# A change to a kernel

A Trainium2 kernel in Tile. Each change is traced through the code before it is run; then its result is given, and at the end why.

## The inputs

From the reference program:

~~~python
D_MODEL = 1024
BATCH = 1
SEQ = 1024
DEPTH = 2
N_MIXERS = 2
N_A_LAYERS = (DEPTH + 1) // 2
N_B_LAYERS = DEPTH // 2
RMS_EPS = 1e-6
LRU_WIDTH = D_MODEL
LRU_HEADS = 4
LRU_BLOCK = LRU_WIDTH // LRU_HEADS
CONV_WIDTH = 4
LRU_C = 8.0
RWKV_HEAD = 64
RWKV_HEADS = D_MODEL // RWKV_HEAD
DECAY_LORA = 64
AAA_LORA = 64
GATE_LORA = 128
RWKV_GN_EPS = 64e-5
MEM_LEN = 256
MEM_HEADS = 4
MEM_HEAD_DIM = D_MODEL // MEM_HEADS
D_FF = 4 * D_MODEL
kernel_name = "hybrid_rglru_rwkv7_memxattn"
~~~

The reference program's inputs, by name, type and shape:

~~~text
x: float32 [1, 1024, 1024]
mem: float32 [1, 256, 1024]
ln_gains: float32 [2, 6, 1024]
mem_norm: float32 [1024]
a_conv_w: float32 [1, 4, 1024]
a_conv_b: float32 [1, 1024]
a_w_in: float32 [1, 1024, 2048]
a_b_in: float32 [1, 2048]
a_gate_w: float32 [1, 2, 4, 256, 256]
a_gate_b: float32 [1, 2, 4, 256]
a_lambda: float32 [1, 1024]
a_w_out: float32 [1, 1024, 1024]
a_b_out: float32 [1, 1024]
b_mu: float32 [1, 6, 1024]
b_w_rkv: float32 [1, 3, 1024, 1024]
b_w0: float32 [1, 1024]
b_w1: float32 [1, 1024, 64]
b_w2: float32 [1, 64, 1024]
b_a0: float32 [1, 1024]
b_a1: float32 [1, 1024, 64]
b_a2: float32 [1, 64, 1024]
b_g1: float32 [1, 1024, 128]
b_g2: float32 [1, 128, 1024]
b_k_k: float32 [1, 1024]
b_k_a: float32 [1, 1024]
b_r_k: float32 [1, 16, 64]
b_gn_g: float32 [1, 1024]
b_gn_b: float32 [1, 1024]
b_w_o: float32 [1, 1024, 1024]
c_w_q: float32 [2, 1024, 1024]
c_w_kv: float32 [2, 1024, 2048]
c_w_o: float32 [2, 1024, 1024]
m_w_up: float32 [2, 1024, 4096]
m_w_down: float32 [2, 4096, 1024]
~~~

## The kernel

This version passes the check below. Parts that the changes do not touch are left out, as marked.

~~~python
from contextlib import ExitStack, contextmanager
import concourse.bass as bass
import concourse.tile as tile
from concourse import mybir
from concourse.masks import make_identity
F32 = mybir.dt.float32
F32R = mybir.dt.float32r
AF = mybir.ActivationFunctionType
ALU = mybir.AluOpType
AX = mybir.AxisListType
PSUM = bass.MemoryType.PSUM
DRAM = bass.MemoryType.DRAM
BUFS = {"u": 45}
LATE = 12
FETCH = (0, 2)
HALVES = 6
START = (1, 2, 2)
UP = (2, 2)
DOWN = (2, 2)
DSUMS = {"t1": ((0, 0), (0, 1), (0, 0)), "t2": ((0, 0), (1, 1), (0, 0)),
         "t3": ((0, 1), (1, 1), (0, 1)), "t4": ((1, 0), (1, 0), (0, 0))}
ROOM = {"w": 2}
MAKE = (4, 5)
D = 1024
KT = 8
EPS = 1e-6
class Nothing:
    def __getattr__(self, name):
        return self
    def __getitem__(self, key):
        return self
    def __call__(self, *a, **k):
        return self
    def __iter__(self):
        return iter([self, self])
class Net:
    def __init__(self, ctx, tc, I, plan=None):
# ... lines 38 to 45 left out
        self.I = I
# ... lines 47 to 52 left out
        self.cpool = ctx.enter_context(tc.tile_pool(name="cp", bufs=1))
        self.up = ctx.enter_context(tc.tile_pool(name="up", bufs=1))
        self.zp = ctx.enter_context(tc.tile_pool(name="zp", bufs=1))
        self.sp = ctx.enter_context(tc.tile_pool(name="sp", bufs=24))
        self.stack_a = self.stack_b = None
        self.psum_layout("pairs")
        self.dp = ctx.enter_context(tc.tile_pool(name="dp", bufs=1, space=DRAM))
# ... lines 60 to 70 left out
    def pin(self, ins):
        return self.tc.keep_in_program_order(ins)
    @contextmanager
    def behind(self):
        with ExitStack() as stack:
            if not self.rec:
                last = {i.engine: i for i in self.nc.cur_bb.bb.instructions}
                for i in last.values():
                    stack.enter_context(self.tc.issue_after(i))
            yield
    @contextmanager
    def line(self, name):
        with ExitStack() as stack:
            if not self.rec:
                last = self.lines.setdefault(name, {})
                for i in last.values():
                    stack.enter_context(self.tc.issue_after(i))
                given = self.nc.cur_bb.bb.instructions
                n = len(given)
            yield
            if not self.rec:
                for i in given[n:]:
                    last[i.engine] = i
    def nm(self, s):
        self.n += 1
        return f"{s}{self.n}"
    def const(self, shape, name):
        return self.cpool.tile(shape, F32, name=name, tag=name)
    def unit(self, dt=F32, tag="u"):
        return self.up.tile([128, 1024], dt, name=self.nm(tag), tag=tag, bufs=BUFS[tag])
    def half_big(self, shape, dt=F32):
        return self.zp.tile([128] + shape, dt, name=self.nm("z"), tag="z", bufs=2)
    def big(self, shape=(8, 512)):
        return [self.half_big(list(shape)) for _ in range(2)]
    def small(self, n=4):
        return self.sp.tile([128, 4], F32, name=self.nm("s"), tag="s")[:, :n]
    def psum_layout(self, kind):
# ... lines 108 to 110 left out
        def pool(stack, bufs):
            return stack.enter_context(self.tc.tile_pool(name=self.nm("pm"), bufs=bufs, space=PSUM))
# ... lines 113 to 121 left out
    def psum(self):
        return self.pp.tile([128, 1024], F32, name=self.nm("p"), tag="p")
    def bank(self, n=0):
        if self.rec:
            return Nothing()
        return self.pqs[n % len(self.pqs)].tile([128, 512], F32, name=self.nm("q"), tag="q")
    def dram(self, shape, dt=F32):
        n = self.nm("d")
        return self.dp.tile(shape, dt, name=n, tag=n)
    def cols(self):
        nc, I = self.nc, self.I
# ... lines 133 to 136 left out
        def add(name, ap, n):
            nonlocal pos
            rows.append((ap.rearrange("a (k p) -> (a k) p", p=128), pos, n * 8))
            self.coli[name] = pos
            pos += n * 8
# ... lines 142 to 157 left out
    def cols_fill(self, queue, upto):
        nc = self.nc
        t = self.unit()
        start = self.col_rows[0][1]
        o = 0
        while self.col_rows and self.col_rows[0][1] + self.col_rows[0][2] <= upto:
            ap, pos, n = self.col_rows.pop(0)
            queue.dma_start(t[o:o + n, 0:128], ap)
            o += n
        p = self.part()
        nc.tensor.transpose(p[:, :o], t[:o, 0:128], self.ident[:o, :o])
        nc.vector.tensor_copy(self.colt[:, start:start + o], p[:, :o])
    def col(self, name, k):
        i = self.coli[name] + k
        return self.colt[:, i:i + 1]
    def colv(self, name, n=8):
        i = self.coli[name]
        return self.colt[:, i:i + n]
    def bcast(self, row):
        t = self.unit()
        self.nc.sync.dma_start(t, row.partition_broadcast(128))
        return t
    def split(self, src, h=None, l=None, view=None, eng=None):
        h = self.unit(F32R) if h is None else h
        l = self.unit(F32R) if l is None else l
        hv, lv = (h, l) if view is None else (view(h), view(l))
        self.nc.scalar.copy(hv, src)
        (eng or self.nc.vector).tensor_tensor(lv, src, hv, ALU.subtract)
        return h, l
# ... lines 187 to 209 left out
    def take(self, desc):
        if self.rec:
            self.plan.append(desc)
            return Nothing(), Nothing()
        i = self.taken
        assert self.plan[i][0] == desc[0], (self.plan[i], desc)
        self.taken += 1
        self.fetch(i)
        return self.parts.pop(i)
    def fetch(self, i):
        if self.rec:
            return
        while self.within(i, self.loaded, self.depth + self.ahead):
            self.raws[self.loaded] = self.load(self.plan[self.loaded])
            self.loaded += 1
            self.advance(i)
        self.advance(i)
    def within(self, i, j, room):
        return j < len(self.plan) and sum(ROOM.get(e[0], 1) for e in self.plan[i + 1:j + 1]) <= room
    def advance(self, i):
        while self.split_done < self.loaded and self.within(i, self.split_done, self.depth):
            j = self.split_done
            raw = self.raws.pop(j)
            kind = self.plan[j][0]
            if kind == "w":
                self.parts[j] = raw, self.split(raw[0])
            else:
                self.parts[j] = self.split(raw)
            self.split_done += 1
    def part(self):
        return self.bank() if self.pqs else self.psum()[:, 0:512]
    def halves(self):
        if self.pqs:
            return [self.bank(n) for n in range(2)]
        p = self.psum()
        return [p[:, 0:512], p[:, 512:1024]]
    def wf(self, w, f):
        return self.take(("f", w[:, f * 128:f * 128 + 128]))
    def wk(self, rows):
        return self.take(("k", rows if isinstance(rows, list) else [rows]))
    def mm3(self, o, a, b, first, last, **kw):
        ah, al = a
        bh, bl = b
        mm = self.nc.tensor.matmul
        mm(o, ah, bh, start=first, stop=False, **kw)
        mm(o, ah, bl, start=False, stop=False, **kw)
        mm(o, al, bh, start=False, stop=last, **kw)
    def rstd(self, src, junk, n=D, eps=EPS, ss=None):
        nc = self.nc
        if ss is None:
            ss = self.small(1)
            nc.scalar.activation(junk, src, AF.Square, accum_out=ss)
        v = self.small(1)
        nc.gpsimd.tensor_scalar(v, ss, 1.0 / n, eps, ALU.mult, ALU.add)
        r = self.small(1)
        nc.gpsimd.tensor_tensor(r, v, self.nhalf[:, :1], ALU.pow)
        return r
    def prenorm_tile(self, x):
        o = self.unit()
        r = self.rstd(x, o)
        self.nc.vector.tensor_scalar(o, x, r, None, ALU.mult)
        return o
    def half(self, n=512, tiles=None):
        m = 1024 // n
        c = KT // m
        tiles = [self.unit(F32R) for _ in range(2 * c)] if tiles is None else tiles
        h, l = tiles[:c], tiles[c:]
        at = lambda t, k: t[k // m][:, (k % m) * n:(k % m) * n + n]
        return [(at(h, k), at(l, k)) for k in range(KT)]
# ... lines 279 to 319 left out
        def parts(name, ts, big=False):
            if big:
                z = self.half_big([4, 1024], F32R)
                st = [z[:, i, :] for i in range(4)]
            else:
                st = [self.unit(F32R) for _ in range(4)]
            for i, t in enumerate(ts):
                self.split(t, st[i], st[2 + i])
            at = lambda o, k: st[o + k // 2][:, (k % 2) * 512:(k % 2) * 512 + 512]
            B[name] = [(at(0, k), at(2, k)) for k in range(4)]
# ... lines 330 to 337 left out
        def sums(name, to, x, y):
            if name == "t2":
                to.extend(self.unit() for _ in range(2))
            for o, m, n in zip(to, x, y):
                nc.vector.tensor_tensor(o, m, n, ALU.subtract)
            parts(name, to)
# ... lines 344 to 374 left out
    def make(self, w, i):
        if i >= len(MAKE):
            self.depth, self.ahead = 2, 0
            self.fetch(self.taken - 1)
            return
        self.depth, self.ahead = 0, 2
        two, first = self.take(("w", w, i))
        self.made[i] = two, first, self.combine_w(two, first)
    def product(self, o, a, b, first, last):
        h, l = a
        for k in range(4):
            ks = slice(k * 128, k * 128 + 128)
            self.mm3(o, (h[:, ks], l[:, ks]), b[k], first and k == 0, last and k == 3, skip_group_check=True)
    def cphase(self, w, n, B, func, evac, then=None, ahead=2):
# ... lines 389 to 407 left out
        def finish(i):
            x, c0, c1, two, first = st[i]
            st[i] = x, [], c0, c1, self.made.pop(i)[2] if i in self.made else self.combine_w(two, first)
        def p6(x, y, c0, c1, A, at):
            self.product(x, A["s2"], B["t2"], False, False)
            nc.scalar.copy(c0[:, b], x)
        def p5(x, y, c0, c1, A, at):
            y.append(self.bank(1 if at < ahead else place(at)))
            self.product(y[0], A["s1"], B["t1"], True, False)
            nc.scalar.copy(c1[:, b], y[0])
        def p7(x, y, c0, c1, A, at):
            self.product(x, A["s3"], B["t3"], False, False)
            nc.vector.tensor_add(c1[:, b], c1[:, b], x)
        def p3(x, y, c0, c1, A, at):
            self.product(y[0], A["s4"], B["b22"], False, True)
            nc.vector.tensor_add(c0[:, b], c0[:, b], y[0])
        def p4(x, y, c0, c1, A, at):
            self.product(x, A["a22"], B["t4"], False, True)
            nc.scalar.activation(c1[:, a], x, func or AF.Copy)
        def end(i):
            c0, c1 = st.pop(i)[2:4]
            if func is not None:
                nc.scalar.activation(c0, c0, func)
                nc.scalar.activation(c1[:, b], c1[:, b], func)
            behind.append(evac(i, c0, c1))
        behind = []
        def rest():
            while behind:
                behind.pop(0)()
        def narrow(i):
            if i >= n - 2:
                self.depth, self.ahead = 2 * (n - 1 - i), 0
        def together(two, mid=lambda: None, late=lambda: None, third=None):
# ... lines 441 to 461 left out
        def second_half():
            self.psum_layout("banks")
            self.catch_up()
# ... lines 465 to 495 left out
    def tile_of(self, z):
        return lambda tt: z[tt // 4][:, :, (tt % 4) * 128:(tt % 4) * 128 + 128]
    def tphase(self, rows, z, post, mid=None):
        zs = {}
        def zsplit(tt):
            if tt < 8:
                zs[tt] = self.split(z(tt), view=lambda t: t.rearrange("p (k t) -> p k t", t=128))
# ... lines 503 to 518 left out
    def catch_up(self):
        while self.later:
            self.later.pop(0)()
# ... lines 522 to 527 left out
        def turn(xs, hf):
            if combine:
                return self.combine_in(xs, hf, nextg, xt)
            xt.append(self.transpose_in(xs, nextg, None if raw is None else (lambda k: raw[hf][:, k, :]),
                                        copies=range(0, KT, 1 + hf)))
        todo, held = {}, {}
        def fetch(tt):
            if tt < 8 and tt not in held:
                held[tt] = self.unit()
                nc.sync.dma_start(held[tt], xsrc[tt * 128:tt * 128 + 128, :])
# ... lines 538 to 558 left out
                def third():
                    nc.vector.tensor_scalar(o, x, rn, None, ALU.mult)
                    st["xs"].append(o)
                    if tt % 4 == 3:
                        self.later.append(lambda xs=st["xs"]: turn(xs, tt // 4))
                        st["xs"] = []
                todo[tt, 2] = third
            todo[tt, 1] = second
        def post(tt, src, ss=None):
            self.catch_up()
            first(tt, src, ss)
            for t, n in ((tt - 1, 1), (tt - 2, 2)) + (((tt, 1), (tt - 1, 2), (tt, 2)) if tt == 7 or mlp and tt == 3 else ()):
                if (t, n) in todo:
                    todo.pop((t, n))()
        return post, xt
    def head(self, x, g, raw=None, beside=(0, 0)):
        xt = []
        ts = [self.unit() for _ in range(8)]
        for i, t in enumerate(ts):
            self.nc.sync.dma_start(t, x[i * 128:i * 128 + 128, :])
        for hf in range(2):
            xs = [self.prenorm_tile(t) for t in ts[hf * 4:hf * 4 + 4]]
            self.memkv(0, beside[hf])
            xt.append(self.transpose_in(xs, g, None if raw is None else (lambda k: raw[hf][:, k, :])))
        return xt
    def lncol(self, layer, i):
        return self.coli["ln"] + (layer * 6 + i) * 8
# ... lines 586 to 601 left out
        nc, I = self.nc, self.I
# ... lines 603 to 607 left out
        def u_head(hd):
            def evac(f, p):
                k = f - 8
                u = self.unit()
                nc.scalar.activation(u, p, AF.Identity, bias=self.col("b_in", f))
                c = self.unit()
                cw = lambda tap: self.col("conv_w", tap * 8 + k)
                nc.vector.tensor_scalar(c, u, cw(3), self.col("conv_b", k), ALU.mult, ALU.add)
                for s in (1, 2, 3):
                    nc.vector.scalar_tensor_tensor(c[:, s:], u[:, :1024 - s], cw(3 - s), c[:, s:], ALU.mult, ALU.add)
                conv[k] = (c, *self.split(c))
            self.fphase(w_in, [8 + 2 * hd, 9 + 2 * hd], xt, evac)
# ... lines 620 to 652 left out
        def y_tiles(fs):
            def evac(f, p):
                y = self.unit()
                nc.scalar.activation(y, p, AF.Gelu_apprx_tanh, bias=self.col("b_in", f))
                ys[f] = y
            self.fphase(w_in, fs, xt, evac)
        def mix(f):
            y, h = ys.pop(f), hs.pop(f)
            for hf in range(2):
                s = slice(hf * 512, hf * 512 + 512)
                nc.vector.tensor_mul(z[hf][:, f, :], y[:, s], h[:, s])
# ... lines 664 to 672 left out
        def post_b(tt, p):
            t = self.unit()
            nc.vector.tensor_add(t, p, bb)
            post(tt, t)
# ... lines 677 to 679 left out
    def memory(self):
        nc, I = self.nc, self.I
        ts = self.mem
        self.mtd = self.dram([4, 128, 1024])
        self.kvd = [self.dram([8, 128, 512]) for _ in range(2)]
        self.kv_done = [0, 0]
        self.kv_store = None
        tiles = [self.unit(F32R) for _ in range(4)]
        self.mt = self.half(256, tiles)
        self.transpose_in([self.prenorm_tile(t) for t in ts], self.coli["mem_norm"], dst=self.mt)
        self.mt_tiles = tiles
    def memory_out(self):
        for i, t in enumerate(self.mt_tiles):
            self.pin(self.nc.sync.dma_start(self.mtd[i], t.bitcast(F32)))
    def memory_again(self):
        tiles = [self.unit(F32R) for _ in range(4)]
        for i, t in enumerate(tiles):
            self.nc.gpsimd.dma_start(t, self.mtd[i])
        self.mt = self.half(256, tiles)
# ... lines 699 to 724 left out
    def kv_flush(self):
        if self.kv_store is not None:
            d, t = self.kv_store
            self.pin(self.nc.sync.dma_start(d, t[:, 0:512]))
            self.kv_store = None
# ... lines 730 to 744 left out
    def xattn(self, layer, xt, post, mid):
        nc, I = self.nc, self.I
        q, kv = {}, []
        def evac(i, c0, c1):
            def rest():
                for j, c in enumerate((c0, c1)):
                    q[2 * i + j] = self.split(c)
                if i == 2:
                    kv.extend(self.kv_load(layer))
                    kv[0][0] = self.split(kv[0][0])
            return rest
# ... lines 756 to 796 left out
        def flip(e):
            h, l = self.unit(F32R), self.unit(F32R)
            for mt, p in enumerate(self.halves()):
                s = slice(mt * 512, mt * 512 + 512)
                for i in range(4):
                    nc.tensor.transpose(p[:, i * 128:i * 128 + 128],
                                        e[:, i * 256 + mt * 128:i * 256 + mt * 128 + 128], self.ident)
                self.split(p, h[:, s], l[:, s])
            return h, l
        def values(hd, hf, pt):
            ph, pl = pt
            for j, p in enumerate(self.halves()):
                c = slice(hd * 256 + j * 128, hd * 256 + j * 128 + 128)
                for mt in range(2):
                    s = slice(mt * 512, mt * 512 + 512)
                    vh, vl = vt[mt]
                    self.mm3(p, (vh[:, c], vl[:, c]), (ph[:, s], pl[:, s]), mt == 0, mt == 1)
                nc.scalar.copy(z[hf][:, 2 * hd + j, :], p)
        steps = [(hd, hf) for hd in range(4) for hf in range(2)]
# ... lines 816 to 831 left out
    def mlp(self, layer, xt, raw, post, late=None):
        nc, I = self.nc, self.I
# ... lines 834 to 842 left out
            def sums():
                r11, r21 = [half(c0)[:, e] for e in range(2)]
                r12, r22 = [half(c1)[:, e] for e in range(2)]
                st = [self.unit() for _ in range(2)]
                s1, s2, s3, s4 = [half(t)[:, e] for t in st for e in range(2)]
                tt = nc.gpsimd.tensor_tensor
                tt(s1, r21, r22, ALU.add)
                tt(s2, s1, r11, ALU.subtract)
                nc.gpsimd.dma_start(to[:, 3:5], half(st[0]))
                tt(s3, r11, r21, ALU.subtract)
                tt(s4, r12, s2, ALU.subtract)
                nc.gpsimd.dma_start(to[:, 5:7], half(st[1]))
            return sums
        self.depth, self.ahead = UP
        left, right = slice(0, 512), slice(512, 1024)
        steps = (("p1", 0, "b11", "x", True, False, ((0, left, True),)),
                 ("p2", 1, "b21", "z", True, True, ((0, left, False),)),
                 ("p5", 3, "t1", "y", True, False, ((1, right, True),)),
                 ("p6", 4, "t2", "x", False, False, ((0, right, True),)),
                 ("p3", 6, "b22", "y", False, True, ((0, right, False),)),
                 ("p7", 5, "t3", "x", False, False, ((1, right, False),)),
                 ("p4", 2, "t4", "x", False, True, ((1, left, True),)))
        seq = [(g, *s) for g in range(4) for s in steps]
        rows, blocks, ops = {}, {}, {}
        def weights(g):
            v = down[g * 1024:g * 1024 + 1024, :].rearrange("(j e p) (n c) -> e n p j c", e=2, p=128, n=2)
            f = rows[g] = {}
            for e, n in ((0, 0), (1, 0), (0, 1), (1, 1)):
                f[e, n] = [self.unit() for _ in range(2)]
                for i, t in enumerate(f[e, n]):
                    nc.sync.dma_start(t.rearrange("p (j c) -> p j c", j=2), v[e, n, :, 2 * i:2 * i + 2, :])
        def block(m):
            if m < len(seq):
                g, _, qa = seq[m][:3]
                blocks[m] = [self.unit() for _ in range(2)]
                for i, t in enumerate(blocks[m]):
                    nc.sync.dma_start(t.rearrange("p (j c) -> p j c", j=2), spill[g][:, qa, 2 * i:2 * i + 2, :])
        def sums(m):
            if m >= len(seq) or seq[m][3] not in DSUMS:
                return []
            f = rows[seq[m][0]]
            o, x, y = DSUMS[seq[m][3]]
            return [lambda i=i: nc.vector.tensor_sub(f[o][i], f[x][i], f[y][i]) for i in range(2)]
        def parts(m):
            if m >= len(seq):
                return []
            ab = ops[m] = [], []
            name = seq[m][3]
            fs = rows[seq[m][0]][DSUMS[name][0] if name in DSUMS else {"b11": (0, 0), "b21": (1, 0), "b22": (1, 1)}[name]]
            return [lambda o=o, t=t: o.append(self.split(t)) for o, ts in zip(ab, (blocks.pop(m), fs)) for t in ts]
        def loads():
            block(0)
            weights(0)
            block(1)
        def first():
            for work in parts(0):
                work()
# ... lines 900 to 904 left out
        for m, (g, name, qa, qb, bank, begins, ends, to) in enumerate(seq):
# ... lines 906 to 913 left out
            A, B = ops.pop(m)
            work = [w for i in soon(m, 24) for w in parts(i)] + [w for i in soon(m, 23) for w in sums(i + 1)]
            line = lambda: self.line("down")
            for p in range(4):
# ... lines 918 to 921 left out
                if begins:
                    ps[bank, p] = self.bank(p + 1)
                o = ps[bank, p]
                for j in range(4):
                    at = slice((j % 2) * 512 + p * 128, (j % 2) * 512 + p * 128 + 128)
                    bt = slice((j % 2) * 512, (j % 2) * 512 + 512)
                    self.mm3(o, [t[:, at] for t in A[j // 2]], [t[:, bt] for t in B[j // 2]],
                             begins and j == 0, ends and j == 3, skip_group_check=True)
                with line():
                    for e, s, new in to:
# ... lines 932 to 956 left out
                        late.pop(0)
TURNS = [[f] for f in range(6)] + [[6, 7]]
SL, SO, ST = (2, 5, 8, 9), (2, 5, 8, 9), (6, 9, 12, 13)
ML, ME, MS = range(9, 17), range(10, 18), range(11, 19)
SE = [lambda nc: nc.gpsimd] * 3 + [lambda nc: nc.vector]
MQ = lambda nc, f: nc.sync if f < 4 else nc.gpsimd
DA = (2, 1)
LD = 3
POST = lambda nc: nc.vector
LC = 0.5 * 0.6065306597126334
def rwkv_consts(self):
    nc = self.nc
    c = self.const
    self.omu = c([128, 48], "omu")
    nc.vector.tensor_scalar(self.omu, self.colv("mu", 48), -1.0, 1.0, ALU.mult, ALU.add)
    self.w0h = c([128, 8], "w0h")
    nc.vector.tensor_scalar(self.w0h, self.colv("w0"), 0.5, None, ALU.mult)
    self.a0h = c([128, 8], "a0h")
    nc.vector.tensor_scalar(self.a0h, self.colv("a0"), 0.5, None, ALU.mult)
    self.kah = c([128, 8], "kah")
    nc.vector.tensor_scalar(self.kah, self.colv("k_a"), 0.5, None, ALU.mult)
    self.kam = c([128, 8], "kam")
    nc.vector.tensor_scalar(self.kam, self.colv("k_a"), -1.0, 1.0, ALU.mult, ALU.add)
    self.nkk = c([128, 8], "nkk")
    nc.vector.tensor_scalar(self.nkk, self.colv("k_k"), -1.0, None, ALU.mult)
    self.ind = c([128, 2], "ind")
    nc.gpsimd.memset(self.ind, 0.0)
    nc.gpsimd.memset(self.ind[0:64, 0:1], 1.0)
    nc.gpsimd.memset(self.ind[64:128, 1:2], 1.0)
    self.id64 = c([128, 64], "id64")
    nc.vector.tensor_add(self.id64, self.ident[:, 0:64], self.ident[:, 64:128])
    self.mask = c([128, 128], "mask")
    nc.gpsimd.memset(self.mask, 1.0)
    for h in range(2):
        r = slice(h * 64, h * 64 + 64)
        for i in range(2):
            m = self.mask[r, i * 64:i * 64 + 64]
            nc.gpsimd.affine_select(m, m, pattern=[[1, 64]], base=i - 1,
                                    channel_multiplier=-1, compare_op=ALU.is_ge, fill=0.0)
    self.db = c([128, 256], "db")
    self.pc = c([128, 128], "pc")
    self.ones = c([128, 128], "ones")
    nc.gpsimd.memset(self.ones, 0.0)
    for h in range(2):
        nc.gpsimd.memset(self.ones[h * 64:h * 64 + 64, h * 64:h * 64 + 64], 1.0)
    self.ones_r = self.cpool.tile([128, 128], F32R, name="ones_r", tag="ones_r")
    nc.vector.tensor_copy(self.ones_r, self.ones)
    self.center = c([128, 128], "center")
    nc.vector.scalar_tensor_tensor(self.center, self.ones, -1.0 / 64, self.ident, ALU.mult, ALU.add)
def rwkv_make_mix(self, X, i, hf, out, js=range(KT // 2)):
    nc = self.nc
    def parts(m):
        h, l = self.split(m)
        out.extend((h[:, s], l[:, s]) for s in (slice(0, 512), slice(512, 1024)))
    ms = []
    for j in js:
        m = self.unit()
        for k in (2 * j, 2 * j + 1):
            o = (k % 2) * 512
            mu = self.col("mu", i * 8 + k)
            nc.scalar.activation(m[:, o:o + 512], X[hf][:, k, :], AF.Copy, scale=self.omu[:, i * 8 + k:i * 8 + k + 1])
            if hf:
                nc.scalar.activation(m[:, o:o + 1], X[0][:, k, 511:512], AF.Identity, scale=mu, bias=m[:, o:o + 1])
            nc.vector.scalar_tensor_tensor(m[:, o + 1:o + 512], X[hf][:, k, :511], mu, m[:, o + 1:o + 512], ALU.mult, ALU.add)
        ms.append(m)
        if len(ms) > 1:
            parts(ms.pop(0))
    parts(ms.pop(0))
def rwkv_lora_weights(self, parts, out):
    nc = self.nc
    raw = self.unit()
    rv = raw.rearrange("p (k c) -> p k c", c=128)
    now, prev = self.unit(), self.unit()
    o = 0
    for w, mu, n in parts:
        nc.sync.dma_start(rv[:, :, o:o + n], w.rearrange("(k p) c -> p k c", p=128))
        o += n
    yield
    o = 0
    for w, mu, n in parts:
        cs = slice(o, o + n)
        i = self.coli["mu"] + mu * 8
        for dst, m in ((now, self.omu[:, mu * 8:mu * 8 + 8]), (prev, self.colt[:, i:i + 8])):
            nc.vector.tensor_tensor(dst.rearrange("p (k c) -> p k c", c=128)[:, :, cs], rv[:, :, cs],
                                    m.unsqueeze(2).broadcast_to([128, 8, n]), ALU.mult)
        o += n
        yield
# ... lines 1044 to 1046 left out
def rwkv_early(self, out):
    I = self.I
    rwkv_consts(self)
    yield
    for parts in ([(I["b_w1"][0], 1, 64), (I["b_a1"][0], 4, 64)], [(I["b_g1"][0], 5, 128)]):
        out.append([])
        yield from rwkv_lora_weights(self, parts, out[-1])
def rwkv(self, X, xt, lw_wa, lw_g, post, mid):
    nc, I = self.nc, self.I
    mm = nc.tensor.matmul
    hgd = self.dram([128, 1024])
    Vd = self.dram([1024, 2, 512])
# ... lines 1059 to 1061 left out
    MVd, STd = (self.dram([128, 8, 2, 1024]) for _ in range(2))
    Mod = self.dram([8, 2, 32, 16, 32])
    Ld = self.dram([4, 2, 2, 2, 16, 32, 32])
    Xd = self.dram([4, 2, 2, 2, 16, 32, 32])
    Xnd = self.dram([8, 2, 16, 32, 32])
# ... lines 1067 to 1073 left out
    for hf in range(2):
        o = hf * 512
        for lw, sh, hid in maps:
            ps = [self.bank() for _ in range(2)]
            for (wh, wl), p in zip(lw, ps):
                for k in range(KT):
# ... lines 1080 to 1097 left out
    stmp = [self.sp.tile([128, 256], F32, name=self.nm("w"), tag="w", bufs=2) for _ in range(2)]
    d01 = self.unit()
    nc.gpsimd.memset(d01, 1.0)
    nc.gpsimd.memset(d01[:, ::64], 0.0)
    ch = lambda t: t.rearrange("p (c t) -> p c t", t=64)
    hr = [slice(0, 64), slice(64, 128)]
    dk, st_k, mg, sol, ld, sm, xts = {}, {}, {}, {}, {}, {}, {}
    def decay(f):
# ... lines 1106 to 1108 left out
        for hf in range(2):
            s = slice(hf * 512, hf * 512 + 512)
            ps = [self.bank() for _ in range(2)]
            for n, (i, j) in enumerate(((0, 0), (0, 1), (1, 0))):
                for p, r in zip(ps, hr):
                    with self.line("decay"):
                        mm(p, wa2[i][r, cs], hwa[j][r, s], start=n == 0, stop=n == 2)
            for t, p, b in zip((lw, a), ps, (self.w0h, self.a0h)):
                nc.scalar.activation(t[:, s], p, AF.Tanh, bias=c1(b), scale=0.5)
# ... lines 1118 to 1122 left out
        IP = self.unit()
        nc.vector.tensor_tensor_scan(IP, d01, lw, 0.0, ALU.mult, ALU.add)
        P = lw
# ... lines 1126 to 1128 left out
        nc.scalar.copy(self.pc.rearrange("p (c q) -> p c q", q=8)[:, :, f], P[:, 63::64])
        dk[f] = a, P, IP
    def prep_head(f, pk):
        a, P, IP = dk[f]
        at = self.unit()
        nc.scalar.activation(at, pk, AF.Copy, scale=self.nkk[:, f:f + 1])
        nc.vector.tensor_mul(IP, IP, pk)
        dk[f] = a, P, IP, at
    def prep_rest(f):
        a, P, IP, at = dk.pop(f)
        kp = self.unit()
        nc.scalar.activation(kp, a, AF.Identity, scale=self.col("k_a", f), bias=self.kam[:, f:f + 1])
        sq = self.unit()
        nc.scalar.activation(sq, at, AF.Square)
        nc.vector.scalar_tensor_tensor(a, a, self.col("k_k", f), IP, ALU.mult, ALU.mult)
        nc.vector.tensor_mul(ch(at)[:, :, 1:], ch(at)[:, :, 1:], ch(P)[:, :, :63])
        nc.sync.dma_start(MVd[:, f, 0, :], at)
        nc.vector.tensor_mul(kp, kp, IP)
        for h in range(2):
            nc.sync.dma_start(STd[hr[h], f, h, :], a[hr[h], :])
            nc.sync.dma_start(STd[hr[h], f, 1 - h, :], kp[hr[h], :])
        st_k[f] = sq, a, at
    def prep(f, pk):
        prep_head(f, pk)
        if f < 6:
            prep_rest(f)
        if f == 7:
            rwkv_make_mix(self, X, 0, 0, xr[0], range(2, 4))
            gram(5)
            rwkv_make_mix(self, X, 0, 1, xr[1])
            prep_rest(6)
    def sums(f):
        ps = sm[f] = self.bank()
        for tt in range(8):
            self.between.append(lambda tt=tt: mm(ps[:, tt * 2:tt * 2 + 2], st_k[f][0][:, tt * 128:tt * 128 + 128], self.ind,
                                                 start=True, stop=True))
    def gram(f):
        sq, a, at = st_k.pop(f)
        ps = sm.pop(f)
        d2 = self.sp.tile([128, 16], F32, name=self.nm("d2"), tag="d2", bufs=3)
        nc.vector.tensor_scalar(d2.rearrange("p (h t) -> p h t", h=2), ps[:, 0:16].rearrange("p (t h) -> p h t", h=2), 1e-24, None, ALU.max)
        nc.vector.reciprocal(d2, d2)
        for par in range(2):
            for h in range(2):
                nc.sync.dma_start(self.db[h * 64:h * 64 + 64, f * 16 + par * 8:f * 16 + par * 8 + 8],
                                  d2[par * 64:par * 64 + 64, h * 8:h * 8 + 8])
        mt = self.unit()
        dv = self.db[:, f * 16:f * 16 + 16].rearrange("p (a t) -> p t a", a=2)
        for e in range(2):
            pg = self.bank()
            for c in range(8):
                s = slice(c * 64, c * 64 + 64)
                sc = slice(e * 512 + c * 64, e * 512 + c * 64 + 64)
                for h in range(2):
                    rs = slice(h * 64, h * 64 + 64)
                    mm(pg[rs, s], a[rs, sc], at[rs, sc], start=True, stop=True)
            nc.vector.tensor_tensor(mt[:, e * 512:e * 512 + 512].rearrange("p (t a i) -> p t a i", a=2, i=64),
                                    pg.rearrange("p (t a i) -> p t a i", a=2, i=64),
                                    dv[:, e * 4:e * 4 + 4].unsqueeze(3).broadcast_to([128, 4, 2, 64]), ALU.mult)
        for h in range(2):
            for b in range(2):
                rs = slice(h * 64 + b * 32, h * 64 + b * 32 + 32)
                nc.sync.dma_start(Ld[f // 2, b, f % 2, h].rearrange("c s t -> s c t"), ch(mt)[rs, :, b * 32:b * 32 + 32])
            nc.sync.dma_start(Mod[f, h], ch(mt)[h * 64:h * 64 + 32, :, 32:64])
    def solve_load(q):
        sol[q] = L, xt_ = [self.unit() for _ in range(2)]
        (nc.sync if q == 3 else nc.gpsimd).dma_start(L, Ld[q].rearrange("b q h c s t -> (b q h c) (s t)"))
        SE[q](nc).memset(xt_, 0.0)
        SE[q](nc).memset(xt_[:, ::33], 1.0)
    def solve(q):
        L, xt_ = sol[q]
        eng = SE[q](nc)
        tmp = stmp[q == 3]
        Lv = L.rearrange("p (s t) -> p s t", t=32)
        xv_ = xt_.rearrange("p (j t) -> p j t", t=32)
        def one(s):
            n, m = s + 1, 31 - s
            tv = tmp[:, :n * m].rearrange("p (j t) -> p j t", t=m)
            with (self.behind() if q == 3 else ExitStack()):
                eng.tensor_tensor(tv, xv_[:, 0:n, s:s + 1].broadcast_to([128, n, m]),
                                  Lv[:, s:s + 1, s + 1:].broadcast_to([128, n, m]), ALU.mult)
                eng.tensor_tensor(xv_[:, 0:n, s + 1:], xv_[:, 0:n, s + 1:], tv, ALU.add)
        for s in range(31):
            if q == 3:
                self.between.append(lambda s=s: one(s))
            else:
                one(s)
    def solve_store(q):
        L, xt_ = sol.pop(q)
        nc.scalar.copy(L[0:64].rearrange("p (s j) -> p s j", j=32), xt_[0:64].rearrange("p (j s) -> p s j", s=32))
        nc.sync.dma_start(Xd[q].rearrange("b q h c s t -> (b q h c) (s t)"), xt_)
        nc.sync.dma_start(Xnd[2 * q:2 * q + 2].rearrange("q h c s t -> (q h c) (s t)"), L[0:64])
    def merge_load(f):
        dma = MQ(nc, f).dma_start
        XT = self.unit()
        (nc.vector if f < 4 else nc.gpsimd).memset(XT, 0.0)
        XN = self.unit()
        xc = ch(XT)
        for h in range(2):
            for b in range(2):
                rs = slice(h * 64 + b * 32, h * 64 + b * 32 + 32)
                dma(xc[rs, :, b * 32:b * 32 + 32], Xd[f // 2, b, f % 2, h].rearrange("c s t -> s c t"))
            dma(XN[h * 64:h * 64 + 32, 0:512].rearrange("p (c t) -> p c t", t=32), Xnd[f, h].rearrange("c s t -> s c t"))
            dma(XN[h * 64:h * 64 + 32, 512:1024].rearrange("p (c t) -> p c t", t=32), Mod[f, h])
        mg[f] = XN, XT
    def merge(f):
        XN, XT = mg.pop(f)
        xc = ch(XT)
        r0 = [slice(h * 64, h * 64 + 32) for h in range(2)]
        r1 = [slice(h * 64 + 32, h * 64 + 64) for h in range(2)]
        ps = self.bank()
        for c in range(16):
            s = slice(c * 32, c * 32 + 32)
            for h in range(2):
                mm(ps[r1[h], s], XN[r0[h], 512 + c * 32:544 + c * 32], XN[r0[h], s], start=True, stop=True, tile_position=(h * 64, h * 64 + 32))
        for h in range(2):
            nc.scalar.copy(XN[r1[h], 512:1024], ps[r1[h], :])
        ps = self.bank()
        for c in range(16):
            s = slice(c * 32, c * 32 + 32)
            for h in range(2):
                mm(ps[r0[h], s], XN[r1[h], 512 + c * 32:544 + c * 32], xc[r1[h], c, 32:64],
                   start=True, stop=True, tile_position=(h * 64 + 32, h * 64))
        for h in range(2):
            nc.scalar.copy(xc[r0[h], :, 32:64], ps[r0[h], :].rearrange("p (c t) -> p c t", t=32))
        xts[f] = XT
    def merge_store(f):
        MQ(nc, f).dma_start(XTd[:, f, :], xts.pop(f))
    def aside(step):
        for fn, steps in ((solve_load, SL), (solve, SO), (solve_store, ST), (merge, ME), (merge_load, ML), (merge_store, MS)):
            for i, at in enumerate(steps):
                if at == step:
                    with (self.behind() if fn != solve else ExitStack()):
                        fn(i)
    self.depth, self.ahead = DA
    decay(0)
    for i, fs in enumerate(TURNS):
        for f in TURNS[i + 1] if i < 6 else []:
            decay(f)
        if len(fs) > 1:
            self.later.append(lambda: rwkv_make_mix(self, X, 0, 0, xr[0], range(2)))
        if i:
            sums(fs[0] - 1)
        self.depth, self.ahead = DA if i != 5 else (DA[0], DA[1] + 1)
        self.fphase(I["b_w_rkv"][0, 1], fs, xk, prep)
        if 0 < i < 6:
            gram(fs[0] - 1)
        aside(i)
    def early(f):
        ld[f] = self.unit()
        nc.sync.dma_start(ld[f], Pd[f * 128:f * 128 + 128, :])
    def evac_r(f, p):
        r = ld.pop(f)
        nc.vector.tensor_mul(r, r, p)
        nc.sync.dma_start(MVd[:, f, 1, :], r)
    for i, fs in enumerate([[0, 1], [2], [3], [4], [5], [6, 7]]):
        for f in fs:
            early(f)
        if i == 5:
            self.later.append(lambda: rwkv_make_mix(self, X, 3, 0, xv[0], range(3)))
        if i in (1, 2):
            sums(5 + i)
        self.depth, self.ahead = DA if i != 4 else (DA[0], DA[1] + 1)
        self.fphase(I["b_w_rkv"][0, 0], fs, xr, evac_r, spread=i == 0)
        if i == 0:
            prep_rest(7)
        if i in (1, 2):
            gram(5 + i)
        aside(len(TURNS) + i)
    rwkv_make_mix(self, X, 3, 0, xv[0], range(3, 4))
    rwkv_make_mix(self, X, 3, 1, xv[1])
    lowr = self.half_big([4, 1024], F32R)
    raw = self.unit()
    nc.sync.dma_start(raw, hgd)
    hg = self.split(raw, lowr[:, 0, :], lowr[:, 1, :])
    raw = self.unit()
    nc.sync.dma_start(raw, I["b_g2"][0])
    g2 = self.split(raw, lowr[:, 2, :], lowr[:, 3, :])
    vk = []
    sv0 = [self.unit() for _ in range(2)]
    def evac_v(f, p):
        cs = slice(f * 128, f * 128 + 128)
        vt = self.unit()
        nc.scalar.copy(vt, p)
        if f == 1:
            self.depth, self.ahead = DA
            with self.behind():
                self.advance(self.taken - 1)
        pr, kp = ld.pop(f)
        nc.vector.scalar_tensor_tensor(pr, pr, self.col("r_k", f), kp, ALU.mult, ALU.mult)
        prs = self.split(pr)
        if f % 2 == 0:
            vk[:] = [self.unit() for _ in range(2)]
        for e in range(2):
            pt = self.bank()
            for i in range(4):
                tt = e * 4 + i
                mm(pt[:, i * 128:i * 128 + 128], vt[:, tt * 128:tt * 128 + 128], self.center, start=True, stop=True)
            nc.scalar.copy(vk[e].rearrange("p (t h g i) -> p t h g i", h=2, g=2, i=64)[:, :, :, f % 2, :],
                           pt.rearrange("p (t h i) -> p t h i", h=2, i=64))
            if f % 2 and e == 0:
                for d in range(2):
                    for h in range(2):
                        nc.sync.dma_start(sv0[d][hr[1 - h], h * 512 + (f - 1) * 64:h * 512 + (f + 1) * 64],
                                          vk[0].rearrange("p (t h i) -> p t h i", h=2, i=128)[hr[d], 0, h, :])
            if f % 2:
                for h in range(2):
                    nc.sync.dma_start(Vd[e * 512:e * 512 + 512, h, (f - 1) * 64:(f + 1) * 64].rearrange("(t p) i -> p t i", p=128),
                                      vk[e].rearrange("p (t h i) -> p t h i", h=2, i=128)[:, :, h, :])
        g1 = self.unit()
        for e in range(2):
            s = slice(e * 512, e * 512 + 512)
            bp = self.bank()
            for i in range(2):
                mm(bp, self.ones_r, prs[i][:, s], start=i == 0, stop=i == 1)
            nc.vector.tensor_mul(vt[:, s], vt[:, s], bp)
            gp = self.bank()
            self.mm3(gp, (g2[0][:, cs], g2[1][:, cs]), (hg[0][:, s], hg[1][:, s]), True, True)
            nc.scalar.activation(g1[:, s], gp, AF.Copy, scale=self.col("gn_g", f))
            nc.vector.scalar_tensor_tensor(vt[:, s], vt[:, s], self.col("gn_b", f), gp, ALU.add, ALU.mult)
# ... lines 1349 to 1351 left out
    def early(f):
        cs = slice(f * 128, f * 128 + 128)
        ld[f] = [self.unit() for _ in range(2)]
        nc.sync.dma_start(ld[f][0], MVd[:, f, 1, :])
        for h in range(2):
            nc.sync.dma_start(ld[f][1][hr[h], :], STd[hr[h], f, 1 - h, :])
    svv = lambda t: t.rearrange("p (h q i) -> p q h i", q=8, h=2)
    heads = [(q, h) for q in range(4) for h in range(2)]
    cst, prs, z, mvb = {}, {}, [], []
    def load(n):
# ... lines 1362 to 1378 left out
        for e in range(2):
            c, cs = 2 * n + e, slice(e * 64, e * 64 + 64)
            cst[c] = dict(st=[t[:, e] for t in sts], mv=mv[:, :, :, cs],
                          pcs=pcs[:, e], pcc=self.pc[:, c * 8:c * 8 + 8].unsqueeze(2), gw=[])
    def load_solved(n):
        if n >= 8:
            return
        xu = self.unit().rearrange("p (q t) -> p q t", t=128)
        nc.sync.dma_start(xu, XTd[:, :, n * 128:n * 128 + 128])
        for e in range(2):
            cst[2 * n + e].update(xt=xu[:, :, e * 64:e * 64 + 64])
    def load_late(n):
# ... lines 1391 to 1394 left out
        for e in range(2):
            sv = sv0[e] if n == 0 else self.unit()
            for h in range(2 if n else 0):
                nc.sync.dma_start(sv[hr[1 - h], h * 512:h * 512 + 512], Vd[n * 128 + e * 64:n * 128 + e * 64 + 64, h, :])
            svs.append(svv(sv))
        gs = [self.unit().rearrange("p (k t) -> p k t", t=128) for _ in range(2)]
# ... lines 1401 to 1404 left out
    def scan_scale(c):
        if c >= 15:
            return
        s = cst[c]
        s["sc"] = self.unit()
        scv = s["sc"].rearrange("p (q w t) -> p q w t", q=8, w=2)
        for g in range(2):
            qs = slice(4 * g, 4 * g + 4)
            nc.gpsimd.tensor_tensor(scv[:, qs], s["st"][g], s["pcc"][:, qs].unsqueeze(3).broadcast_to([128, 4, 2, 64]), ALU.mult)
    def scan_gram(c, g):
        if c >= 16:
            return
        s = cst[c]
        s["pv", g] = [self.bank(h).rearrange("p (q w) -> p q w", q=4) for h in range(2)]
        for q in range(4):
            for h in range(2):
                with self.line("gram"):
                    mm(s["pv", g][h][:, q, :], s["st"][g][hr[h], q].rearrange("p w t -> p (w t)"), s["mv"][hr[h], 4 * g + q],
                       start=True, stop=True)
    def scan_mask(c, g):
        if c >= 16:
            return
        s = cst[c]
        pv = s.pop(("pv", g))
        gw = self.unit().rearrange("p (q h w) -> p q h w", q=4, h=2)
        for h in range(2):
            nc.vector.tensor_tensor(gw[:, :, h, :], pv[h], self.mask.unsqueeze(1).broadcast_to([128, 4, 128]), ALU.mult)
            nc.scalar.copy(gw[hr[h], :, h, 0:64], s["mv"][hr[h], 4 * g:4 * g + 4, 0, :])
        s["gw"].append(gw)
    def scan_keys(c, g):
        if c >= 15:
            return
        s = cst[c]
        if not g:
            s["gk"] = self.unit().rearrange("p (q h i) -> p q h i", q=8, h=2)
        tp = self.bank(g).rearrange("p (q h i) -> p q h i", q=4, h=2)
        for q in range(4):
            nc.tensor.transpose(tp[:, q].rearrange("p h i -> p (h i)"), s["sc"][:, (4 * g + q) * 128:(4 * g + q) * 128 + 128], self.ident)
        nc.scalar.copy(s["gk"][:, 4 * g:4 * g + 4], tp)
    yq = lambda t: t.rearrange("p (q i) -> p q i", i=64)
    over = lambda t: t.unsqueeze(2).broadcast_to([128, 8, 64])
    def post_var(c):
        s = cst[c]
        y = s["y"]
        var = s["n"] = self.sp.tile([128, 8], F32, name=self.nm("g8"), tag="g8", bufs=8)
        for q in range(8):
            nc.scalar.activation(y[:, 512 + q * 64:576 + q * 64], y[:, q * 64:q * 64 + 64], AF.Square,
                                 accum_out=var[:, q:q + 1])
        nc.gpsimd.tensor_scalar(var, var, 1.0 / 64, 64e-5, ALU.mult, ALU.add)
        nc.gpsimd.tensor_tensor(var, var, self.nhalf[:, :8], ALU.pow)
    def post_norm(c):
        s = cst[c]
        y, var = s["y"], s["n"]
        POST(nc).tensor_tensor(yq(y[:, 0:512]), yq(y[:, 0:512]), over(var), ALU.mult)
    def flip_out(c):
        s = cst.pop(c)
        y, (g1, g2) = s["y"], s["gs"]
        p = self.bank(c + 1)
        for q in range(4):
            nc.tensor.transpose(p[:, q * 128:q * 128 + 128], y[:, q * 128:q * 128 + 128], self.ident)
        if c % 2 == 0:
            z.append(self.unit().rearrange("p (k t) -> p k t", t=128))
        t = slice((c % 2) * 64, (c % 2) * 64 + 64)
        o = z[-1][:, :, t]
        nc.vector.tensor_mul(o, p.rearrange("p (k t) -> p k t", t=64), g1[:, :, t])
        nc.gpsimd.tensor_add(o, o, g2[:, :, t])
# ... lines 1471 to 1497 left out
    for h in range(2):
        nc.gpsimd.memset(cst[0]["sv"][hr[h], :, h, :], 0.0)
    for c in range(16):
        if c == 15:
# ... lines 1502 to 1509 left out
        sv, mv, pcc, xtc, pcs = s["sv"], s["mv"], s["pcc"], s["xt"], s["pcs"]
        dbv = self.db[:, 0:128].rearrange("p (q a t) -> p q a t", a=2, t=8)[:, :, c % 2, c // 2:c // 2 + 1]
        W, U, S, wsb = [], [], [], []
        y = self.unit()
        yp = self.bank(c)
        Y = yp.rearrange("p (q i) -> p q i", i=64)
        def values(m):
            ph = self.bank(m)
            reg = [ph[:, x * 256:x * 256 + 256].rearrange("p (q i) -> p q i", i=64) for x in range(2)]
            W.append(reg[0]); U.append(reg[1]); S.append(reg[0])
            for q, h in heads:
                mm(W[m][hr[h], q, :], s["gw"][m][:, q, h, 0:64], sv[:, m * 4 + q, h, :], start=True, stop=True)
            w_ = y[:, 512 + m * 256:768 + m * 256].rearrange("p (q i) -> p q i", i=64)
            nc.scalar.copy(w_, W[m])
            wsb.append(w_)
        def decayed(m):
            for h in range(2):
                nc.gpsimd.tensor_tensor(pcs[hr[h], m * 4:m * 4 + 4, :], sv[hr[h], m * 4:m * 4 + 4, h, :],
                                        pcc[hr[h], m * 4:m * 4 + 4].broadcast_to([64, 4, 64]), ALU.mult)
        def from_state(m):
            for q, h in heads:
                mm(Y[hr[h], m * 4 + q, :], mv[hr[h], m * 4 + q, 1, :], sv[hr[h], m * 4 + q, h, :],
                   start=(m == 0 and q == 0), stop=False)
        def solved(m):
            qs = slice(m * 4, m * 4 + 4)
            for q, h in heads:
                mm(U[m][hr[h], q, :], xtc[hr[h], m * 4 + q, :], wsb[m][hr[h], q, :], start=True, stop=True)
            for h in range(2):
                nc.vector.tensor_tensor(sv[hr[h], qs, h, :], U[m][hr[h]], dbv[hr[h], qs].broadcast_to([64, 4, 64]), ALU.mult)
        def update(m):
            qs = slice(m * 4, m * 4 + 4)
            for q, h in heads:
                mm(S[m][hr[h], q, :], s["gk"][:, m * 4 + q, h, :], sv[:, m * 4 + q, h, :], start=True, stop=True)
            for h in range(2):
                nc.vector.tensor_add(cst[c + 1]["sv"][hr[h], qs, h, :], pcs[hr[h], qs, :], S[m][hr[h]])
        def output():
            for m in range(2):
                for q, h in heads:
                    mm(Y[hr[h], m * 4 + q, :], s["gw"][m][:, q, h, 64:128], sv[:, m * 4 + q, h, :], start=False,
                       stop=(m == 1 and q == 3))
            nc.scalar.copy(y[:, 0:512], yp)
            s["y"] = y
# ... lines 1552 to 1612 left out
def kernel(**inputs):
# ... lines 1614 to 1617 left out
    arrays, I = {}, {}
    for name in inputs:
        a = np.ascontiguousarray(inputs[name])
        arrays["in_" + name] = a
        I[name] = nc.dram_tensor("in_" + name, a.shape, mybir.dt.from_np(a.dtype), kind="ExternalInput").ap()
    out = nc.dram_tensor("out", (1, 1024, 1024), F32, kind="ExternalOutput").ap()
# ... lines 1624 to 1631 left out
~~~

## The check

Each version is built for the chip and then run in the instruction-level simulator with its race detector on. The run must end, and the outputs must be finite and agree with the reference within bounds. A version can fail by a data race, a semaphore race, a deadlock, NaN or inf, wrong values, a read of memory that it has not written, or a refusal by the build. The simulator fills memory that was never written with NaN and refuses most reads of bytes that still belong to an earlier tile. Tile gives a tile its slot at its first write; tiles of one tag take their slots in the order in which the code first writes them, while other ready work may be reordered; a deadlock over slots is found when the kernel is built.

## Change 1, to the kernel above

~~~diff
--- before.py
+++ after.py
@@ -993,7 +993,8 @@
             m = self.mask[r, i * 64:i * 64 + 64]
             nc.gpsimd.affine_select(m, m, pattern=[[1, 64]], base=i - 1,
                                     channel_multiplier=-1, compare_op=ALU.is_ge, fill=0.0)
-    self.db = c([128, 256], "db")
+    self.db = c([128, 128], "db")
+    self.d2 = c([128, 128], "d2")
     self.pc = c([128, 128], "pc")
     self.ones = c([128, 128], "ones")
     nc.gpsimd.memset(self.ones, 0.0)
@@ -1165,31 +1166,27 @@
     def gram(f):
         sq, a, at = st_k.pop(f)
         ps = sm.pop(f)
-        d2 = self.sp.tile([128, 16], F32, name=self.nm("d2"), tag="d2", bufs=3)
+        d2 = self.d2[:, f * 16:f * 16 + 16]
         nc.vector.tensor_scalar(d2.rearrange("p (h t) -> p h t", h=2), ps[:, 0:16].rearrange("p (t h) -> p h t", h=2), 1e-24, None, ALU.max)
         nc.vector.reciprocal(d2, d2)
-        for par in range(2):
-            for h in range(2):
-                nc.sync.dma_start(self.db[h * 64:h * 64 + 64, f * 16 + par * 8:f * 16 + par * 8 + 8],
-                                  d2[par * 64:par * 64 + 64, h * 8:h * 8 + 8])
         mt = self.unit()
-        dv = self.db[:, f * 16:f * 16 + 16].rearrange("p (a t) -> p t a", a=2)
+        mv_ = mt.rearrange("p (c h t) -> p c h t", h=2, t=64)
+        dv = d2.rearrange("p (h t) -> p t h", h=2)
         for e in range(2):
             pg = self.bank()
-            for c in range(8):
-                s = slice(c * 64, c * 64 + 64)
-                sc = slice(e * 512 + c * 64, e * 512 + c * 64 + 64)
-                for h in range(2):
-                    rs = slice(h * 64, h * 64 + 64)
-                    mm(pg[rs, s], a[rs, sc], at[rs, sc], start=True, stop=True)
-            nc.vector.tensor_tensor(mt[:, e * 512:e * 512 + 512].rearrange("p (t a i) -> p t a i", a=2, i=64),
-                                    pg.rearrange("p (t a i) -> p t a i", a=2, i=64),
+            for c in range(4):
+                for par, h in ((0, 0), (1, 1), (1, 0), (0, 1)):
+                    s = slice((2 * c + h) * 64, (2 * c + h) * 64 + 64)
+                    sc = slice(e * 512 + (2 * c + par) * 64, e * 512 + (2 * c + par) * 64 + 64)
+                    mm(pg[hr[par], s], a[hr[h], sc], at[hr[h], sc], start=True, stop=True, tile_position=(h * 64, par * 64))
+            nc.vector.tensor_tensor(mv_[:, e * 4:e * 4 + 4], pg.rearrange("p (c h t) -> p c h t", h=2, t=64),
                                     dv[:, e * 4:e * 4 + 4].unsqueeze(3).broadcast_to([128, 4, 2, 64]), ALU.mult)
         for h in range(2):
-            for b in range(2):
-                rs = slice(h * 64 + b * 32, h * 64 + b * 32 + 32)
-                nc.sync.dma_start(Ld[f // 2, b, f % 2, h].rearrange("c s t -> s c t"), ch(mt)[rs, :, b * 32:b * 32 + 32])
-            nc.sync.dma_start(Mod[f, h], ch(mt)[h * 64:h * 64 + 32, :, 32:64])
+            for par in range(2):
+                for b in range(2):
+                    rs = slice(par * 64 + b * 32, par * 64 + b * 32 + 32)
+                    nc.sync.dma_start(Ld[f // 2, b, f % 2, h, par::2].rearrange("c s t -> s c t"), mv_[rs, :, h, b * 32:b * 32 + 32])
+                nc.sync.dma_start(Mod[f, h, :, par::2], mv_[par * 64:par * 64 + 32, :, h, 32:64])
     def solve_load(q):
         sol[q] = L, xt_ = [self.unit() for _ in range(2)]
         (nc.sync if q == 3 else nc.gpsimd).dma_start(L, Ld[q].rearrange("b q h c s t -> (b q h c) (s t)"))
@@ -1294,6 +1291,11 @@
             prep_rest(7)
         if i in (1, 2):
             gram(5 + i)
+        if i == 3:
+            for par in range(2):
+                for h in range(2):
+                    nc.sync.dma_start(self.db.rearrange("p (f a t) -> p f a t", a=2, t=8)[hr[h], :, par],
+                                      self.d2.rearrange("p (f h t) -> p f h t", h=2, t=8)[hr[par], :, h])
         aside(len(TURNS) + i)
     rwkv_make_mix(self, X, 3, 0, xv[0], range(3, 4))
     rwkv_make_mix(self, X, 3, 1, xv[1])
~~~

### Trace

1. The diff, hunk by hunk.
- Hunk 1: `db` shrinks from [128, 256] to [128, 128]; a new constant `d2` of [128, 128] appears in `cpool`.
- Hunk 2a: `d2` in `gram` becomes columns `f*16:f*16+16` of `self.d2`; the four small DMAs into `db` and the `sp` tag "d2" go.
- Hunk 2b: `mt` is viewed as (c=8, h=2, t=64); the matmuls into bank `pg` write partitions `hr[par]`, read partitions `hr[h]`, and carry `tile_position=(h*64, par*64)`; `dv` comes straight from `d2`.
- Hunk 2c: the stores to `Ld` and `Mod` use `par::2` on the chunk axis, 12 DMAs per `f`.
- Hunk 3: at `i == 3` of the r loop, four SBUF-to-SBUF DMAs fill `db` from `self.d2`.

2. Space. `db` loses 512 B per partition, `d2` adds 512 B, and three slots of tag "d2" go. No growth. The later reader uses `self.db[:, 0:128]`, and f=7 ends at column 7*16+16 = 128, so the smaller shape holds.

3. Meaning of `d2`. `sums` computes `mm(ps[:, tt*2:tt*2+2], sq[:, tt*128:+128], self.ind)`, so partition p is token tt*128+p and column tt*2+h is head h. After the rearranges, `d2[p, h*8+t]` is the reciprocal for token t*128+p, head h. Token t*128+par*64+i is row i of chunk 2t+par, so partitions `hr[par]` hold chunks of parity par.

4. Do the new products line up with `dv`? For e, c, par, h the source columns `sc` are chunk 8e+2c+par, which is tile t = 4e+c with parity par. The output lies at partitions `hr[par]`, column block 2c+h.
- e=0, c=0, (0,0): chunk 0, head 0, partitions 0-63, columns 0-63.
- e=0, c=0, (1,1): chunk 1, head 1, partitions 64-127, columns 64-127.
- e=0, c=0, (1,0): chunk 1, head 0, partitions 64-127, columns 0-63.
- e=0, c=0, (0,1): chunk 0, head 1, partitions 0-63, columns 64-127.
- e=1, c=3, (0,1): `sc` = 512+384 = 896..960, chunk 14, columns 448-511.
All 128 x 512 elements are written once. `dv[p, t, h]` with t = 4e+c scales the row of token t*128+p for head h, which matches the output partition. The shapes [128, 4, 2, 64] agree, with one PSUM input only.

5. The stores. `mv_[par*64+b*32+s, t, h, b*32+j]` is the diagonal block b of chunk 2t+par. `Ld[..., h, par::2]` has shape [8, 32, 32] with index t meaning chunk 2t+par; rearranged to (s, c, t) it is [32, 8, 32], equal to the source. `Mod[f, h]` is [32, 16, 32]; `[:, par::2]` gives [32, 8, 32] from rows 0-31, columns 32-63 of the chunk. Both parities cover all 16 chunks, each element once, in contiguous runs of 32 floats.

6. `db`. The old content was `db[h*64+i, f*16+par*8+t] = d2[par*64+i, h*8+t]`. The new DMA writes `db[hr[h], f, a=par, t]` from `d2[hr[par], f, h, t]`, shape [64, 8, 8] on both sides: the same content. Is all of `self.d2` written by then? `gram(0..4)` runs in the TURNS loop at i=1..5, `gram(5)` in `prep` at f=7, and `gram(6)`, `gram(7)` at i=1, 2 of the r loop. i=3 follows all eight, and Tile tracks the dependency. The only printed reader left is `dbv` in the scan loop, further down. A reader of `db` in the omitted lines cannot be checked.

7. Tile positions. The Trainium skill, "TensorE: Matmul & The Clock Gate", says the row position must equal the start partition of the operands and the column position the start partition of the output. Row is h*64 with operands at `hr[h]`; column is par*64 with output at `hr[par]`. All four pairs are legal. Every matmul has `start=True, stop=True`; clearing the written-bits leaves the data, and nothing accumulates, so values are unharmed by that.

8. Neighbours on TensorE: do different row tiles write the same bank and quadrant? The Trainium skill, "PSUM — Partial Sum Buffer", states that two TensorE writes from different row tiles of one tiling mode into one bank x quadrant raise the collision error, that software must synchronise them, and that PSUM is to be guarded by bank x quadrant, not by address. Tile gives two TensorE instructions queue order only, which is not enough across row tiles; each row tile needs its own PSUM tile unless the writes are otherwise kept apart.
In the old code row tile 0 wrote only quadrants 0-1 of `pg` and row tile 64 only quadrants 2-3, so no quadrant saw two row tiles. The new sequence for one bank, as (row tile, quadrants):
- m1 (0; 0-1), m2 (64; 2-3), m3 (0; 2-3), m4 (64; 0-1), then c=1: m5 (0; 0-1), m6 (64; 2-3).
- m1 and m2: different row tiles, different quadrants; clean.
- m2 and m3: adjacent, row tile 64 then row tile 0, both on quadrants 2-3 of `pg`.
- m3 and m4: different quadrants; clean.
- m4 and m5: adjacent, row tile 64 then row tile 0, both on quadrants 0-1.
- m1 and m4 also share quadrants 0-1 from different row tiles.
The last trip (c=3) repeats the m2/m3 pair, in both banks and for every f.

9. Does a line close it? All 16 matmuls write the single tile `pg = self.bank()`. Their column blocks differ (m2 at 64-127, m3 at 0-63), and no wait or separate bank stands between them. The TensorE page says matmuls start and end in program order, yet those on different row groups run concurrently, starting a few nanoseconds apart. Order of completion therefore does not keep the writes apart in time. One counter-thought: m2 and m3 share a column group, which might serialise them in the array. The measured four-row-tile packing, all at column position 0, runs concurrently, so a shared column group gives no such guarantee. The pair m2/m3 is two unordered writes of 64 columns from different row tiles into one bank x quadrant.

10. Remaining places. The removed `db` DMAs took with them the wait of the `mt` multiply on those DMAs; the multiply now reads `d2` after `reciprocal` on the same engine, which Tile guards. Tag "u" keeps one `mt` per `gram`, so slot order is unchanged. `gram(f)` writes disjoint columns of `self.d2`, with no reuse. No hand-written semaphores are touched.

11. Weighing. Indices, shapes, first writes and tile positions all close (steps 3 to 7). The open fault is step 8: from the first `gram(0)`, bank `pg` is written in the same quadrants by row tiles 0 and 64 back to back, with nothing between them, on every schedule since the pairs are inherent in the loop. The forecast is a PSUM bank conflict reported as a data race; a refusal by the builder for the same pattern is the lesser alternative, and a pass would need the detector to overlook row tiles.

Verdict before the run: it fails with a data race (chance of passing: 17 in 100).

### Result

The version failed with a data race.

~~~text
PsumBankConflict: PSUM bank conflict (core 0): PE WRITE(q1774_10789) and the earlier PE WRITE(q1774_10789) both use PSUM bank 0, partitions 64-95, and nothing orders them: the earlier instruction is PE instruction #6481 and engine PE is only synchronized with PE instructions through #6417. PSUM collision: two Tensor Engine matmuls from different row tiles (stationary operands at SBUF partitions 64 and 0, tiling mode 64x64) write the same PSUM bank quadrant (partitions 64-127 and 64-127) without ordering. The PE array runs different row tiles of one tiling mode concurrently; on trn2 this is NRT error 1004 (PSUM_COLLISION) at 4 or more fp32 columns per matmul and silently wrong sums at 1-2 columns.
Prior Instruction I-10791 :  PE Matmult out=[dt.float32@q1774_10789_set+32832:[[512, 64], [1, 64]]] in=[dt.float32@u1755_10662_set+65600:[[1024, 64], [1, 64]], dt.float32@u1739_10550_set+65600:[[1024, 64], [1, 64]]] start_tensor_calc=True stop_tensor_calc=True tile_size=(64, 64) tile_position=(64, 64) 
Current Instruction I-10792 :  PE Matmult out=[dt.float32@q1774_10789_set+32768:[[512, 64], [1, 64]]] in=[dt.float32@u1755_10662_set+64:[[1024, 64], [1, 64]], dt.float32@u1739_10550_set+64:[[1024, 64], [1, 64]]] start_tensor_calc=True stop_tensor_calc=True tile_size=(64, 64) tile_position=(0, 64) 
~~~

## Trying a fix

Step 8 found it: I-10791 and I-10792 are its m2 and m3, row tiles 64 and 0, both writing partitions 64-127 of bank 0 in `pg`. Each row tile needs its own bank; a bank per `h` gives that, still with two per `gram`.

~~~diff
--- before.py
+++ after.py
@@ -1172,14 +1172,13 @@
         mt = self.unit()
         mv_ = mt.rearrange("p (c h t) -> p c h t", h=2, t=64)
-        dv = d2.rearrange("p (h t) -> p t h", h=2)
-        for e in range(2):
+        for h in range(2):
             pg = self.bank()
-            for c in range(4):
-                for par, h in ((0, 0), (1, 1), (1, 0), (0, 1)):
-                    s = slice((2 * c + h) * 64, (2 * c + h) * 64 + 64)
-                    sc = slice(e * 512 + (2 * c + par) * 64, e * 512 + (2 * c + par) * 64 + 64)
+            for c in range(8):
+                s = slice(c * 64, c * 64 + 64)
+                for par in range(2):
+                    sc = slice((2 * c + par) * 64, (2 * c + par) * 64 + 64)
                     mm(pg[hr[par], s], a[hr[h], sc], at[hr[h], sc], start=True, stop=True, tile_position=(h * 64, par * 64))
-            nc.vector.tensor_tensor(mv_[:, e * 4:e * 4 + 4], pg.rearrange("p (c h t) -> p c h t", h=2, t=64),
-                                    dv[:, e * 4:e * 4 + 4].unsqueeze(3).broadcast_to([128, 4, 2, 64]), ALU.mult)
+            nc.vector.tensor_tensor(mv_[:, :, h, :], pg.rearrange("p (c t) -> p c t", t=64),
+                                    d2[:, h * 8:h * 8 + 8].unsqueeze(2).broadcast_to([128, 8, 64]), ALU.mult)
         for h in range(2):
             for par in range(2):
~~~

Each `pg` now sees one row tile, while its two column tiles write different quadrants. Eight chunk pairs of 64 columns fill 512 columns, one bank, so the bank count stays two per `gram`, and the multiply shapes agree at [128, 8, 64]. Slot reuse waits for the multiply. The stores keep their layout. What remains is a fault hidden behind the first one, in the strided stores or the late fill of `db`; their indices close, so a pass is likely. Chance of passing: 90 in 100.

The patched version passed the check.

The run confirms that one `self.bank()` tile per `h` clears the conflict and that no hidden second fault shows; the patched version was not run on a chip. The lines that set how many banks `self.bank()` can hand out are left out; if both tiles of a `gram` got the same bank, the second would wait for the multiply that reads the first. That each row tile needs its own bank was put too strictly: before the change both row tiles wrote one bank, on different quadrants, and passed, and a wait between the writes would also order them. The patch cures the fault and keeps the change's stores, `self.d2` and the late fill of `db`. It gives up the alternation of the two row tiles, which now meet only where `h` changes. No other printed place needs mending.

## Why change 1 failed

The rule is in the message and in the Trainium skill, "PSUM — Partial Sum Buffer": writes from different row tiles of one tiling mode into one bank × quadrant, with nothing to order them, can collide, whatever their columns. These matmuls write 64 fp32 columns, so a chip would be harmed (not run). The vendor text quoted there says that two row tiles cannot access one bank at the same time, whatever the quadrant; the measurement there was made on one bank × quadrant. Before the change, `mm(pg[rs, s], a[rs, sc], at[rs, sc], ...)` kept each row tile on its own quadrants.

The trace in hindsight. Step 8 decided it, and step 9 confirmed that nothing orders the pair. The result settles step 11's doubts: the builder accepts the pattern and the detector does track row tiles.

The second pair, m4/m5 on quadrants 0-1, was not reported; the patched version removes it too, since each `pg` has one row tile. That the failing call is `gram(0)` is likely, but the message does not name `f`. Step 6 left readers of `db` in omitted lines unchecked; the patched version keeps the same `db` fill and passes in the simulator.

To carry over. When a change alters which row tiles write a PSUM bank, or which partitions they write, as here, list each matmul as (row tile, bank, quadrants). Check that no bank × quadrant is written by two row tiles of one tiling mode without a wait or an explicit drain, even in disjoint columns.
